# A change to a kernel

A Trainium2 kernel in raw Bass for eight cores. Each change is traced through the code before it is run; then its result is given, and at the end why.

## The inputs

From the reference program:

~~~python
D_MODEL = 1024
BATCH = 1
SEQ = 1024
DEPTH = 1
CHUNK = 64
N_META = 16
N_HEADS = 8
HEAD_DIM = 64
V_HEAD_DIM = 2 * HEAD_DIM
QK_COLS = N_HEADS * 2 * HEAD_DIM
ATTN_WIDTH = N_HEADS * V_HEAD_DIM
ROPE_DIMS = HEAD_DIM // 4
ROPE_THETA = 500000.0
Q_BLOCK = 128
NEG_INF = -1e30
CONV_WIDTH = D_MODEL
CONV_K = 31
SPLIT_IDX = [QK_COLS, 2 * QK_COLS, 2 * QK_COLS + ATTN_WIDTH,
             2 * QK_COLS + ATTN_WIDTH + 2 * CONV_WIDTH]
IN_COLS = 2 * QK_COLS + ATTN_WIDTH + 2 * CONV_WIDTH + 2 * D_MODEL
PEER_HEADS = 8
PEER_KEYS = 128
PEER_N = PEER_KEYS * PEER_KEYS
PEER_DKEY = 256
PEER_TOPK = 16
PEER_TOKEN_BLOCK = 128
LN_EPS = 1e-5
DEEPNORM_ALPHA = (2 * DEPTH) ** 0.25
DEEPNORM_BETA = (8 * DEPTH) ** -0.25
kernel_name = "hybrid_diffattn_conformer_peer_block"
~~~

The reference program's inputs, by name, type and shape, before any split over the cores:

~~~text
x: float32 [1, 1024, 1024]
meta: float32 [16, 1024]
ln_in_g: float32 [1024]
ln_in_b: float32 [1024]
w_in: float32 [1, 1024, 7168]
b_in: float32 [1, 7168]
lambda_q1: float32 [1, 64]
lambda_k1: float32 [1, 64]
lambda_q2: float32 [1, 64]
lambda_k2: float32 [1, 64]
subln_g: float32 [1, 128]
w_attn_proj: float32 [1, 1024, 1024]
dw_kernel: float32 [1, 31, 1024]
dw_bias: float32 [1, 1024]
conv_ln_g: float32 [1, 1024]
conv_ln_b: float32 [1, 1024]
w_conv_proj: float32 [1, 1024, 1024]
b_conv_proj: float32 [1, 1024]
w_out: float32 [1, 1024, 1024]
b_out: float32 [1, 1024]
ln1_g: float32 [1, 1024]
ln1_b: float32 [1, 1024]
peer_wq: float32 [1, 1024, 2048]
peer_subkeys: float32 [1, 8, 2, 128, 128]
peer_u: float32 [1, 16384, 1024]
peer_v: float32 [1, 16384, 1024]
ln2_g: float32 [1, 1024]
ln2_b: float32 [1, 1024]
~~~

## The kernel

This version passes the check below. Parts that the changes do not touch are left out, as marked.

~~~python
import math
import concourse.bass as bass
from concourse import mybir
F32 = mybir.dt.float32
F32R = mybir.dt.float32r
U32 = mybir.dt.uint32
ACT = mybir.ActivationFunctionType
ALU = mybir.AluOpType
AX = mybir.AxisListType
CORES = 8
P = 128
D = 1024
KD = D // P
T = 1024
M = 16
L = T + M
CHUNK = 64
HEADS = 8
HD = 64
ROT = HD // 8
TAPS = 31
PAD = TAPS - 1
# ... lines 23 to 25 left out
TILES = T // P + 1
BANK = 512
# ... lines 28 to 34 left out
META = PAD + T
# ... lines 36 to 64 left out
        self.raw, self.hi, self.lo, self.landed, self.made = [], [], [], [], []
# ... lines 66 to 80 left out
class Chain:
    def __init__(self, eng, sem):
        self.eng, self.sem, self.n = eng, sem, 0
    def mark(self, ins):
        ins.then_inc(self.sem, 1)
        self.n += 1
        return self.n
    def then(self, ins):
        self.eng.wait_ge(self.sem, self.mark(ins))
# ... lines 90 to 95 left out
def encoder_block(nc, A, out):
    def sem(name):
        return nc.alloc_semaphore(name=name)
    base = 16512
    def place(name, shape, at, dt=F32):
        return nc.alloc_sbuf_tensor_at(name, shape, dt, offset=base + at)
    KB = 1024
# ... lines 103 to 107 left out
    VA = KT + HALF * L * 4
    hT = place("hT", [P, 2, KD, COLS], X, F32R)
    hT_hi, hT_lo = hT[:, 0, :, :], hT[:, 1, :, :]
    kT = place("kT", [P, HALF, L], KT)
    v_sb = place("v_sb", [P, TILES, BANK], VA)
    W = VA + TILES * BANK * 4
    h_own = place("h_own", [P, D], W)
    UP = W + 4 * KB
    u_pad = place("u_pad", [P, KD, PAD + P], UP)
    YC = UP + KD * (PAD + P) * 4
    y_conv = place("y_conv", [P, KD, P], YC)
    MK = YC + 4 * KB
    kmask = place("kmask", [P, L], MK, F32R)
    PR = MK + L * 4
# ... lines 122 to 131 left out
    SM = QT + 6 * KB + 64
# ... lines 133 to 149 left out
    zT_hi, zT_lo = (x[:, :, 704:704 + P] for x in (hT_hi, hT_lo))
# ... lines 151 to 154 left out
    z = place("z", [P, KD, P], YC)
    o_sq = place("o_sq", [P, 2, HALF, P], YC)
# ... lines 157 to 167 left out
    h1T_hi = place("h1T_hi", [P, KD, P], TAIL + 4 * KB, F32R)
    h1T_lo = place("h1T_lo", [P, KD, P], TAIL + 8 * KB, F32R)
# ... lines 170 to 174 left out
    h1T = place("h1T", [P, KD, P], X + 44 * KB)
# ... lines 176 to 195 left out
    at = SM
    def small(name, shape, dt=F32):
        nonlocal at
        n = 4
        for x in shape[1:]:
            n *= x
        h = place(name, shape, at, dt)
        at += (n + 31) // 32 * 32
        return h
    cos_t = small("cos_t", [P, TILES, ROT])
    sin_t = small("sin_t", [P, TILES, ROT])
# ... lines 207 to 215 stand in the diff
    sub_g = small("sub_g", [P, 2])
    stats = small("stats", [P, 2, 6])
    mv = small("mv", [P, 2, 2])
    std = small("std", [P, 2, 2])
    negmax = small("negmax", [P, 2])
    sums = small("sums", [P, 2, 2])
    rr = small("rr", [P, 2, 2])
    o_ms = small("o_ms", [P, 5, HEADS])
    iota = small("iota", [P, KEYS])
    eps = small("eps", [P, 1])
    ln_sum = small("ln_sum", [P, 2, 3])
    PS = nc.alloc_psum_tensor("ps", [P, 8, BANK], F32)
    raw_in = [sem(f"raw_in{j}") for j in range(SLOTS)]
    hi_made, lo_made, used = sem("hi_made"), sem("lo_made"), sem("used")
    first_in, rope_in, mask_in, param_in = sem("first_in"), sem("rope_in"), sem("mask_in"), sem("param_in")
    qkb_in, vb_in = sem("qkb_in"), sem("vb_in")
    x_first = [sem("x_first0"), sem("x_first1")]
    x_in = [sem("x_in0"), sem("x_in1")]
    x_used, ln_var, ln_std, ln_xn = sem("x_used"), sem("ln_var"), sem("ln_std"), sem("ln_xn")
    ln_tr, ln_hi, ln_lo = sem("ln_tr"), sem("ln_hi"), sem("ln_lo")
    chain, act_chain, eps_set = sem("chain"), sem("act_chain"), sem("eps_set")
# ... lines 237 to 243 stand in the diff
    y_tr, y_ev, y_var, y_std, y_hat = (sem("y_" + x) for x in ("tr", "ev", "var", "std", "hat"))
    z_tr, z_s, z_hi, z_lo = (sem("z_" + x) for x in ("tr", "s", "hi", "lo"))
    tgb_in, cdb_in, ga_ev, ga_th = (sem(x) for x in ("tgb_in", "cdb_in", "ga_ev", "ga_th"))
    o_small, o_var, o_std, o_norm = (sem("o_" + x) for x in ("small", "var", "std", "norm"))
    o_biased = sem("o_biased")
    o_tr, o_hi, o_lo = (sem("o_" + x) for x in ("tr", "hi", "lo"))
    m_done, m_tr, m_hi, m_lo, m_late = (sem("m_" + x) for x in ("done", "tr", "hi", "lo", "late"))
    o_late = sem("o_late")
    ln1_in, r_var, r_std, h1_done = (sem(x) for x in ("ln1_in", "r_var", "r_std", "h1_done"))
    h_tr, h_hi, h_lo, h_all = (sem("h_" + x) for x in ("tr", "hi", "lo", "all"))
    sub_in = sem("sub_in")
    qy_ev, qy_tr, qy_tev, qy_s, qy_sev = (sem("qy_" + x) for x in ("ev", "tr", "tev", "s", "sev"))
    cv_found, cv_exp, picked, p_tr, p_ev = (sem(x) for x in ("cv_found", "cv_exp", "picked", "p_tr", "p_ev"))
    ge, g_mm, g_ev = (sem(x) for x in ("ge", "g_mm", "g_ev"))
    hot_dve, hot_act, hot_bare = (sem(x) for x in ("hot_dve", "hot_act", "hot_bare"))
    vt, cf_done, ch, cl = sem("vt"), sem("cf_done"), sem("ch"), sem("cl")
    ln2_in, f_first, f_var, f_std = (sem(x) for x in ("ln2_in", "f_first", "f_var", "f_std"))
    f_done, f_out = sem("f_done"), sem("f_out")
# ... lines 262 to 271 left out
    def hi(i):
        return part_slot[ring.hi[i]][:, :]
    def lo(i):
        return part_slot[ring.lo[i]][:, :]
# ... lines 276 to 281 left out
    W_AT = [(5, j * P) for j in range(4)] + [(6, P + j * P) for j in range(3)] + [(5, 0), (5, P)]
    W_RUNS = [(0, 4), (4, 3), (7, 2)]
    AHEAD = (2, 2)
    FILL = 7
    def fill_bank(g):
        return FILL if g < len(FILL_GROUPS) - 1 else 4
    def half_tiles(bank, f, n=P):
        return PS[:, bank, :].rearrange("p (k c) -> p k c", k=4)[:, :, 0:n]
    LN_ROWS = [P] * 8 + [PAD + M]
    def ln_cols(j):
# ... lines 292 to 297 stand in the diff
        return b % 3 != 2
    def batch_count(b):
        return len([x for x in range(b + 1) if scaled_by_act(x) == scaled_by_act(b)])
    def fused(x):
        return x % 8 in (3, 6)
# ... lines 303 to 306 left out
    def qkv_done(eng, half, u):
        first = qkv_first(half)
        if u == 0:
            eng.wait_ge(used, first + 4)
        elif u == TILES:
            eng.wait_ge(used, first + 8)
        elif u == 2 * TILES:
# ... lines 314 to 319 stand in the diff
        @block.sync
        def _(sp):
            sp.dma_start(xin[:, 0, :], A["x"][0]).then_inc(x_first[0], 16)
            for dst, src in ((ln_g[:, :], row(A["ln_in_g"])), (ln_b[:, :], row(A["ln_in_b"])),
                             (identity[:, :], A["identity"])):
                sp.dma_start(dst, src).then_inc(first_in, 16)
# ... lines 326 to 337 left out
            for f in range(2):
                w = slice(f * BANK, f * BANK + BANK)
# ... lines 340 to 343 left out
        def _(pool):
            for dst, src in ((cos_t[:, :, :], A["rope_cos"]), (sin_t[:, :, :], A["rope_sin"])):
                pool.dma_start(dst, src).then_inc(rope_in, 16)
            for j in range(2, TILES):
# ... lines 348 to 350 left out
                else:
                    pool.dma_start(xin[0:PAD + M, j % 2, :], A["halo_meta"]).then_inc(x_in[j % 2], 16)
                if j == 2:
                    pool.dma_start(qk_bias[:, :], row(A["qk_bias"][0])).then_inc(qkb_in, 16)
            for dst, src in ((mask_raw[:, :], A["kmask"]), (qsel_raw[:, :], A["qsel"])):
                pool.dma_start(dst, src).then_inc(mask_in, 16)
            for dst, src in ((chan[:, :, :], A["chan"]), (taps[:, :, :], A["taps"]), (hmask[:, :], A["hmask"]),
# ... lines 358 to 360 left out
                pool.dma_start(dst, src).then_inc(param_in, 16)
# ... lines 362 to 364 left out
            def bias_rows(dst, name, halves, count):
                for g, half_row in zip(halves, dst):
                    pool.dma_start(half_row[:, :], row(A[name][g * BANK:g * BANK + BANK])).then_inc(count, 16)
            bias_rows(tg, "gate_bias", range(4), tgb_in)
            for dst, name, count in ((cd, "b_conv_proj", cdb_in), (v_bias, "v_bias", vb_in), (out_bias, "b_out", ln1_in),
                                     (ln1_g, "ln1_g", ln1_in), (ln1_b, "ln1_b", ln1_in)):
                bias_rows(dst, name, range(2), count)
# ... lines 372 to 374 left out
        def _(pe):
            def three(dst, w_hi, w_lo, x_hi, x_lo, first, last):
# ... lines 377 to 379 left out
            def project(dst, x_hi, x_lo, first_chunk, quarters=range(4), halves=None):
                for q in quarters:
# ... lines 382 to 385 left out
                    for e in range(2):
                        k = 2 * q + e
                        w = slice(e * BANK, e * BANK + BANK)
                        ins = three(dst, x_hi[:, k, :], x_lo[:, k, :], hi(c)[:, w], lo(c)[:, w], k == 0, k == KD - 1)
                    ins.then_inc(used, 1)
            def whole(dst, xs, c, first, last):
                pe.wait_ge(raw_in[ring.raw[c]], ring.landed[c])
                for e in range(2):
                    ins = nc.tensor.matmul(dst, xs[e], raw(c)[:, e * BANK:e * BANK + BANK], start=first and e == 0,
                                           stop=last and e == 1)
                ins.then_inc(used, 1)
            def turn_half(src, f, banks, done, count):
                pe.wait_ge(done, f + 1)
                for k in range(4):
                    ins = nc.tensor.transpose(PS[:, banks[f], k * P:k * P + P],
                                              src[:, (4 * f + k) * P:(4 * f + k + 1) * P], identity[:, :])
                ins.then_inc(count, 1)
            def turn(src, banks, count):
                for f in range(2):
                    for k in range(4):
                        ins = nc.tensor.transpose(PS[:, banks[f], k * P:k * P + P],
                                                  src[:, (4 * f + k) * P:(4 * f + k + 1) * P], identity[:, :])
                    ins.then_inc(count, 1)
            def turn_ln(j):
                n = LN_ROWS[j]
                src = h_own[:, :] if j == 0 else xn[:, j % 2, :]
# ... lines 412 to 414 left out
                for f in range(2):
                    for k in range(4):
                        ins = nc.tensor.transpose(PS[:, ln_bank(f), k * P:k * P + n],
                                                  src[0:n, (4 * f + k) * P:(4 * f + k + 1) * P], identity[0:n, 0:n])
                    ins.then_inc(ln_tr, 1)
            pe.wait_ge(first_in, 48)
            def glu_piece(x):
# ... lines 422 to 426 left out
                both = PS[:, FILL, 0:2 * n].rearrange("p (s t) -> p s t", s=2)
                for k in range(KD):
                    w = slice(k * P, k * P + P)
                    if k == KD - 1:
                        nc.tensor.matmul(PS[:, FILL, 0:n], lo(c)[:, w], hT_hi[:, k, 0:n], start=False, stop=False)
                    ins = nc.tensor.matmul(both, hi(c)[:, w], hT[:, :, k, 0:n], start=k == 0, stop=k == KD - 1)
                    if k < KD - 1:
                        nc.tensor.matmul(PS[:, FILL, 0:n], lo(c)[:, w], hT_hi[:, k, 0:n], start=False, stop=False)
                ins.then_inc(used, 1)
            own_hi, own_lo = (x[:, :, OWN:OWN + P] for x in (hT_hi, hT_lo))
            def branch_piece(x):
                g, q = divmod(x, 4)
                conv = FILL_GROUPS[g][0] == "conv"
                if g == len(FILL_GROUPS) - 1:
                    pe.wait_ge(at_ex, 4 * HALF)
                elif g and q == 0:
                    pe.wait_ge(ga_ev, g)
                if conv and q == 0:
# ... lines 445 to 457 stand in the diff
                for q in range(4):
                    c = first + q
                    pe.wait_ge(lo_made, ring.made[c])
# ... lines 461 to 466 stand in the diff
                        ins.then_inc(used, 1)
                if not one:
                    ins.then_inc(pj, 1)
            def turn_qk(half, u):
                _, n = tile_cols(unit_tile(u))
                pe.wait_ge(qk_rope, half * 10 + u + 1)
                if u >= 2:
                    pe.wait_ge(tk_ev, half * 10 + u - 1)
# ... lines 475 to 477 left out
                ins.then_inc(tk, 1)
            def scores(half, h):
                g = half * HALF + h
                def run(m, i, at, last):
                    r = slice(m * HD, m * HD + HD)
                    c, n = KEY_RUNS[m][i]
                    if at == 0:
# ... lines 485 to 493 left out
                for i in range(2):
                    for at in range(2):
                        for m in range(2):
                            run(m, i, at, at_s if m == 0 and i == 1 and at == 1 else None)
# ... lines 498 to 500 left out
            def turn_weights(half, h, runs):
# ... lines 502 to 506 left out
                for b in runs:
# ... lines 508 to 510 left out
                    for j in range(j0, j0 + count):
                        n = P if j < TILES - 1 else M
                        bank, at = W_AT[j]
                        ins = nc.tensor.transpose(PS[0:n, bank, at:at + P], prob[:, 1, j * P:j * P + n],
                                                  identity[:, :])
                    ins.then_inc(at_tr, 1)
            def sum_values(half, h):
                g = half * HALF + h
                for j in range(TILES):
                    if j == 0:
                        pe.wait_ge(at_wt, 3 * g + 2)
                    elif j == W_RUNS[2][0]:
                        pe.wait_ge(at_wt, 3 * g + 3)
                    n = P if j < TILES - 1 else M
                    ins = nc.tensor.matmul(PS[:, 6, 0:P], wT[0:n, j, :], v_sb[0:n, j, h * P:h * P + P],
# ... lines 526 to 528 left out
            for half in range(2):
# ... lines 530 to 534 left out
                for u in range(2 * TILES + 1):
# ... lines 536 to 539 left out
                    qkv_unit(half, u)
                    if half == 1 and u == 2 * TILES - 1:
                        pe.wait_ge(conv_done, 2 * (TAPS - 1))
                        pe.wait_ge(at_oev, HALF)
                        pe.wait_ge(glu_copied, 2 * KD)
# ... lines 545 to 556 stand in the diff
                    turn(y_tok, (5, 6), z_tr)
                fill = branch_piece if half else glu_piece
                ahead = AHEAD[half]
                for x in range(ahead):
                    fill(x)
# ... lines 562 to 584 left out
            def early(dst, x_hi, x_lo, first_chunk, first, last):
                for e in range(2):
                    c = first_chunk + e
                    pe.wait_ge(lo_made, ring.made[c])
                    for y in range(2):
                        k, w = 2 * e + y, slice(y * BANK, y * BANK + BANK)
                        ins = three(dst, x_hi[:, k, :], x_lo[:, k, :], hi(c)[:, w], lo(c)[:, w], first and k == 0,
                                    last and k == 3)
                    ins.then_inc(used, 1)
            def late(dst, x, first_chunk, first, last):
                for e in range(2):
                    whole(dst, [x[:, 2 * e + y, :] for y in range(2)], first_chunk + e, first and e == 0, last and e == 1)
# ... lines 597 to 657 left out
            for i in range(C_V - C_U):
# ... lines 659 to 676 left out
                elif i >= COEFS and i - COEFS in (0, 2):
# ... lines 678 to 680 left out
            def second(i, f):
# ... lines 682 to 684 left out
                w = slice(f * BANK, f * BANK + BANK)
                return three(PS[:, 4 + f, :], c_hi[:, b % 2, j, :], c_lo[:, b % 2, j, :], hi(c)[:, w], lo(c)[:, w],
# ... lines 687 to 700 left out
        def _(act):
            made = 0
            def high(upto):
                nonlocal made
                for i in range(made, min(upto, CHUNKS)):
                    if i in WHOLE:
                        continue
# ... lines 708 to 710 left out
                    nc.scalar.activation(hi(i), raw(i), ACT.Copy).then_inc(hi_made, 1)
                made = max(made, min(upto, CHUNKS))
            c = Chain(act, act_chain)
            def ln_moments(j):
# ... lines 715 to 719 left out
                nc.scalar.activation(mv[0:n, u, 0:1], total, ACT.Copy, scale=1.0 / D)
                c.then(nc.scalar.activation(shift, total, ACT.Copy, scale=-1.0 / D))
                c.then(nc.scalar.activation(xn[0:n, u, :], xin[0:n, u, :], ACT.Square, bias=shift, accum_out=square))
                nc.scalar.activation(std[0:n, u, 1:2], square, ACT.Sqrt, bias=eps[0:n, :],
                                     scale=1.0 / D).then_inc(ln_std, 1)
            def root(j):
                act.wait_ge(ln_var, j + 1)
                n, u = LN_ROWS[j], j % 2
                nc.scalar.activation(std[0:n, u, 1:2], std[0:n, u, 0:1], ACT.Sqrt).then_inc(ln_std, 1)
            def high_ln(j):
# ... lines 730 to 737 stand in the diff
                    act.wait_ge(turned, f + 1)
                    nc.scalar.activation(dst[:, 4 * f:4 * f + 4, :], half_tiles(banks[f], f), ACT.Copy,
                                         scale=scale).then_inc(count, 1)
            def glu_out(j):
# ... lines 742 to 745 left out
            def tap_products(upto):
                nonlocal taken
                for x in range(taken, min(upto, 2 * TAPS)):
                    if fused(x):
                        continue
# ... lines 751 to 753 left out
                    for y in range(4):
                        j = 4 * q + y
                        src = u_pad[:, j, k:k + P]
                        if k == 0:
                            ins = nc.scalar.activation(y_conv[:, j, :], src, ACT.Identity, bias=chan[:, 2, j:j + 1],
                                                       scale=taps[:, j, 0:1])
                        else:
                            ins = nc.scalar.activation(prod[q][:, y, :], src, ACT.Copy, scale=taps[:, j, k:k + 1])
# ... lines 762 to 771 left out
            def qk_copy(half, u):
                c0, n = tile_cols(unit_tile(u))
                act.wait_ge(tk, half * 10 + u + 1)
                src = half_tiles(4 + u % 2, 0, n)
                if u == 0:
                    nc.scalar.activation(qT[:, :, :], src, ACT.Copy, scale=HD ** -0.5).then_inc(tk_ev, 1)
                else:
                    nc.scalar.activation(kT[:, :, c0 - OWN:c0 - OWN + n], src, ACT.Copy).then_inc(tk_ev, 1)
            def v_copy(half, u):
# ... lines 781 to 787 stand in the diff
                    act.wait_ge(at_mx, 2 * g + 2)
                    act.wait_ge(at_mix, g)
                    if g >= 2:
                        act.wait_ge(at_rr, g - 1)
                else:
                    act.wait_ge(at_tr, 3 * g)
                nc.scalar.activation(prob[:, m, :], S[m], ACT.Exp, bias=negmax[:, m:m + 1],
                                     accum_out=sums[:, g % 2, m:m + 1]).then_inc(at_ex, 1)
            def weights_copy(g, runs):
                for b in runs:
                    j0, count = W_RUNS[b]
                    act.wait_ge(at_tr, 3 * g + b + 1)
                    bank, at = W_AT[j0]
                    full = count if b < 2 else count - 1
                    ins = nc.scalar.activation(wT[:, j0:j0 + full, :].rearrange("p j t -> p (j t)"),
                                               PS[:, bank, at:at + full * P], ACT.Copy)
                    if b == 2:
                        bank, at = W_AT[TILES - 1]
                        ins = nc.scalar.activation(wT[0:M, TILES - 1, :], PS[0:M, bank, at:at + P], ACT.Copy)
# ... lines 807 to 816 left out
            for half in range(2):
# ... lines 818 to 822 left out
                for u in range(2 * TILES + 1):
# ... lines 824 to 835 left out
                    if half == 1 and u == 2 * TILES:
                        for f in range(2):
                            act.wait_ge(y_tr, f + 1)
                            nc.scalar.activation(y_tok[:, f * BANK:f * BANK + BANK], PS[:, 6 + f, :],
                                                 ACT.Copy).then_inc(y_ev, 1)
# ... lines 841 to 844 left out
                    elif u == TILES + 2:
                        act.wait_ge(mask_in, 32)
                        nc.scalar.activation(kmask[:, :], mask_raw[:, :], ACT.Copy).then_inc(mask_made, 1)
                        nc.scalar.activation(qsel[:, :], qsel_raw[:, :], ACT.Copy).then_inc(mask_made, 1)
# ... lines 849 to 858 left out
                if half:
                    for f in range(2):
                        act.wait_ge(z_tr, f + 1)
                        for k in range(4 * f, 4 * f + 4):
                            ins = nc.scalar.activation(z[:, k, :], PS[:, 5 + f, (k % 4) * P:(k % 4 + 1) * P], ACT.Silu,
                                                       bias=chan[:, 4, k:k + 1], scale=chan[:, 3, k:k + 1])
                        ins.then_inc(z_s, 1)
                for h in range(HALF):
# ... lines 867 to 880 left out
                    elif h == 0:
                        act.wait_ge(used, C_FILL)
                        for f in range(2):
                            act.wait_ge(z_s, f + 1)
                            nc.scalar.activation(zT_hi[:, 4 * f:4 * f + 4, :], z[:, 4 * f:4 * f + 4, :],
                                                 ACT.Copy).then_inc(z_hi, 1)
# ... lines 887 to 891 left out
                    nc.scalar.activation(o_all[:, g, :], PS[:, 6, 0:P], ACT.Copy, scale=rr[:, g % 2, 0:1]).then_inc(at_oev, 1)
# ... lines 893 to 901 left out
            nc.scalar.activation(oT_late[:, :, :], half_tiles(7, 1), ACT.Copy, scale=sub_g[:, 1:2]).then_inc(o_late, 1)
# ... lines 903 to 908 left out
            nc.scalar.activation(mT_late[:, :, :], half_tiles(3, 1), ACT.Copy, scale=0.5).then_inc(m_late, 1)
# ... lines 910 to 913 left out
            def query_copy(g):
# ... lines 915 to 917 left out
                nc.scalar.activation(q_tok[:, g % 2, :], PS[:, g % 2, :], ACT.Copy).then_inc(qy_ev, 1)
            def turned_copy(g):
# ... lines 920 to 922 left out
                nc.scalar.activation(qyT[:, g % 2, :, :], half_tiles(2 + g % 2, 0), ACT.Copy).then_inc(qy_tev, 1)
            def score_copy(g):
                act.wait_ge(qy_s, g + 1)
                nc.scalar.activation(s[:, 4 * g:4 * g + 4, :], half_tiles(4 + g % 2, 0), ACT.Copy).then_inc(qy_sev, 1)
            for g in range(4):
                high(C_QUERY + 4 * g + 8)
                if g == 0:
                    act.wait_ge(h_lo, 2)
                    nc.scalar.activation(h1T[:, :, :], PS[:, 6:8, :].rearrange("p f (k t) -> p (f k) t", t=P),
                                         ACT.Copy).then_inc(h_all, 1)
# ... lines 933 to 944 left out
            def gate_copy(b):
                act.wait_ge(g_mm, b + 1)
                t = BATCH * b
                nc.scalar.activation(gate_tab[:, :, t:t + BATCH], PS[:, b % 2, :].rearrange("p (t a) -> p a t", t=BATCH),
                                     ACT.Copy).then_inc(g_ev, 1)
            def high_coef(b):
# ... lines 951 to 953 left out
                nc.scalar.activation(c_hi[:, b % 2, :, :], gate_tab[:, 4 * b:4 * b + 4, :], ACT.Copy).then_inc(ch, 1)
            for i in range(C_V - C_U):
# ... lines 956 to 966 left out
                elif i == SEARCH + 24:
                    act.wait_ge(cv_found, 1)
                    nc.scalar.activation(pick[:, 2, :, :], pick[:, 2, :, :], ACT.Exp).then_inc(cv_exp, 1)
                elif i == PICKS:
                    act.wait_ge(p_tr, 1)
                    nc.scalar.activation(picks[:, :, :].rearrange("p j t -> p (j t)"), PS[:, 2, 0:3 * P],
                                         ACT.Copy).then_inc(p_ev, 1)
                elif i in (COEFS + 2, COEFS + 5):
# ... lines 975 to 986 left out
        def _(dve):
            c = Chain(dve, chain)
            made = 0
            def low(upto):
                nonlocal made
                for i in range(made, min(upto, CHUNKS)):
                    if i in WHOLE:
                        continue
                    dve.wait_ge(hi_made, ring.made[i])
                    nc.vector.tensor_tensor(lo(i), raw(i), hi(i).bitcast(F32),
                                            ALU.subtract).then_inc(lo_made, 1)
# ... lines 998 to 1002 left out
            def variance(n, u, count):
                c.then(nc.vector.bn_aggr(mv[0:n, u, :], stats[0:n, :, :].rearrange("p a b -> p (a b)")))
                nc.vector.tensor_scalar(std[0:n, u, 0:1], mv[0:n, u, 1:2], LN_EPS, None, ALU.add).then_inc(count, 1)
            def norm(j):
                n, u = LN_ROWS[j], j % 2
                dst = h_own[:, :] if j == 0 else xn[0:n, u, :]
# ... lines 1009 to 1015 left out
                nc.vector.scalar_tensor_tensor(dst, xin[0:n, u, :], mv[0:n, u, 0:1], ln_g[0:n, :], ALU.subtract,
# ... lines 1017 to 1019 left out
                dve.wait_ge(x_used, j + 1)
                nc.vector.scalar_tensor_tensor(dst, dst, std[0:n, u, 1:2], ln_b[0:n, :], ALU.mult,
                                               ALU.add).then_inc(ln_xn, 1)
            def low_ln(j):
# ... lines 1024 to 1032 stand in the diff
                    k = slice(4 * f, 4 * f + 4)
                    dve.wait_ge(high_made, f + 1)
                    nc.vector.scalar_tensor_tensor(dst[:, k, :], half_tiles(banks[f], f), scale,
                                                   high_part[:, k, :].bitcast(F32), ALU.mult,
                                                   ALU.subtract).then_inc(count, 1)
            def glu_add(x):
# ... lines 1039 to 1042 left out
                dst = (glu_a if value else glu_t)[:, j % 2, :]
# ... lines 1044 to 1048 left out
                nc.vector.scalar_tensor_tensor(dst, glu_parts[:, 0, :], chan[:, 1 - value, j:j + 1],
                                               glu_parts[:, 1, :], ALU.add, ALU.add).then_inc(glu_sum, 1)
            def glu_mix(j):
                dve.wait_ge(glu_ev, j + 1)
                dve.wait_ge(glu_sum, 2 * j + 2)
                nc.vector.scalar_tensor_tensor(u_pad[:, j, :], glu_t[:, j % 2, :], 1.0, glu_a[:, j % 2, :], ALU.add,
                                               ALU.mult).then_inc(u_done, 1)
            taken = 2
            def add_taps(upto):
                nonlocal taken
                for x in range(taken, min(upto, 2 * TAPS)):
# ... lines 1060 to 1062 left out
                    if fused(x):
                        for j in range(4 * q, 4 * q + 4):
                            ins = nc.vector.scalar_tensor_tensor(y_conv[:, j, :], u_pad[:, j, k:k + P],
                                                                 taps[:, j, k:k + 1], y_conv[:, j, :], ALU.mult,
                                                                 ALU.add)
                    else:
                        dve.wait_ge(tap_done, len([z for z in range(x + 1) if not fused(z)]))
                        y = y_conv[:, 4 * q:4 * q + 4, :]
                        ins = nc.vector.tensor_tensor(y, y, prod[q][:, :, :], ALU.add)
# ... lines 1072 to 1077 stand in the diff
            low(2)
            norm(1)
            low(4)
            def qk_out(half, u):
                t = unit_tile(u)
                _, n = tile_cols(t)
                done = half * 10 + u
                qkv_done(dve, half, u)
                if u >= 2:
# ... lines 1087 to 1093 stand in the diff
                r1, r2 = xm[:, :, 0:ROT], xm[:, :, ROT:2 * ROT]
                cs, sn = (y[0:n, t, :].unsqueeze(1).to_broadcast([n, 8, ROT]) for y in (cos_t, sin_t))
                for j, (a, b) in enumerate(((r1, cs), (r2, sn), (r2, cs), (r1, sn))):
                    ins = nc.vector.tensor_tensor(rot[0:n, j, :, :], a, b, ALU.mult)
                c.then(ins)
                nc.vector.tensor_tensor(r1, rot[0:n, 0, :, :], rot[0:n, 1, :, :], ALU.subtract)
                nc.vector.tensor_tensor(r2, rot[0:n, 2, :, :], rot[0:n, 3, :, :], ALU.add).then_inc(qk_rope, 1)
# ... lines 1101 to 1105 left out
            def mix(half, h):
# ... lines 1107 to 1114 left out
                nc.vector.scalar_tensor_tensor(prob[:, 1, :], prob[:, 1, :], rr[:, g % 2, 1:2], prob[:, 0, :],
                                               ALU.mult, ALU.add).then_inc(at_mix, 1)
            def branch_add(x):
                kind, g = FILL_GROUPS[x]
                dst = tg[g] if kind == "gate" else cd[g]
# ... lines 1120 to 1122 left out
                nc.vector.tensor_tensor(dst[:, :], PS[:, fill_bank(x), :], dst[:, :], ALU.add).then_inc(ga_ev, 1)
            def mean_squares(f):
                hs = slice(f * HALF, f * HALF + HALF)
# ... lines 1126 to 1128 left out
                nc.vector.scalar_tensor_tensor(o2, v_bias[f][:, :], lam[:, 4:5], o2, ALU.mult,
                                               ALU.add).then_inc(o_biased, 1)
# ... lines 1131 to 1133 left out
                nc.vector.tensor_reduce(o_ms[:, 0, hs], o_sq[:, 0, :, :], AX.X, ALU.add)
                dve.wait_ge(o_small, f + 1)
                c.then(nc.vector.tensor_reduce(o_ms[:, 3, hs], o_sq[:, 1, :, :], AX.X, ALU.add))
            for half in range(2):
                first = qkv_first(half)
                fill = C_FILL if half else C_GLU
                if half == 1:
                    dve.wait_ge(u_done, KD)
                    nc.vector.tensor_tensor(u_pad[:, :, 0:PAD], u_pad[:, :, 0:PAD],
                                            hmask[:, :].unsqueeze(1).to_broadcast([P, KD, PAD]),
# ... lines 1144 to 1149 left out
                for u in range(2 * TILES + 1):
# ... lines 1151 to 1164 left out
                    if half == 1 and u == 2 * TILES:
# ... lines 1166 to 1169 left out
                        nc.vector.tensor_scalar(y_tok[:, :], y_tok[:, :], mv[:, 0, 0:1], std[:, 0, 1:2], ALU.subtract,
                                                ALU.mult).then_inc(y_hat, 1)
                if half == 0:
                    dve.wait_ge(param_in, 9 * 16)
                    c.then(nc.vector.tensor_tensor(lamp[:, :, :], lamv[:, 0:4:2, :], lamv[:, 1:4:2, :], ALU.mult))
                    nc.vector.tensor_reduce(lam[:, 0:2], lamp[:, :, :], AX.X, ALU.add).then_inc(lam_sum, 1)
                    nc.vector.tensor_scalar(taps[:, :, :], taps[:, :, :], 0.5, None, ALU.mult).then_inc(halved, 1)
                    nc.vector.tensor_scalar(sub_g[:, 1:2], sub_g[:, 0:1], 1.0 - LAM_INIT, None, ALU.mult)
                    dve.wait_ge(lam_exp, 1)
                    c.then(nc.vector.tensor_tensor(lam[:, 2:3], lam[:, 0:1], lam[:, 1:2], ALU.subtract))
# ... lines 1180 to 1185 stand in the diff
                low(fill + 3)
                if half == 0:
                    glu_add(1)
                low(fill + 4)
                mix(half, 0)
                for h in range(HALF):
# ... lines 1192 to 1202 left out
                    if half == 1 and h == 0:
                        for f in range(2):
                            k = slice(4 * f, 4 * f + 4)
                            dve.wait_ge(z_hi, f + 1)
                            nc.vector.tensor_tensor(zT_lo[:, k, :], z[:, k, :], zT_hi[:, k, :].bitcast(F32),
                                                    ALU.subtract).then_inc(z_lo, 1)
                    if half == 1 and h == 1:
                        mean_squares(0)
                    if half == 1 and h == 2:
                        dve.wait_ge(ln1_in, 96)
                        for f in range(2):
                            w = slice(f * BANK, f * BANK + BANK)
                            nc.vector.scalar_tensor_tensor(h_own[:, w], h_own[:, w], ALPHA, out_bias[f][:, :], ALU.mult,
                                                           ALU.add).then_inc(halved, 1)
# ... lines 1217 to 1228 left out
            nc.vector.tensor_scalar(o_ms[:, 0, :], o_ms[:, 0, :], 1.0 / P, LN_EPS, ALU.mult, ALU.add)
            c.then(nc.vector.tensor_scalar(o_ms[:, 4, :], o_ms[:, 2, :], -1.0, 1.0, ALU.mult, ALU.add))
            nc.vector.scalar_tensor_tensor(o_ms[:, 1, :], o_ms[:, 3, :], 1.0 / P, o_ms[:, 2, :], ALU.mult, ALU.mult)
            c.then(nc.vector.tensor_tensor(o_ms[:, 0, :], o_ms[:, 0, :], o_ms[:, 4, :], ALU.mult))
            nc.vector.tensor_tensor(o_ms[:, 1, :], o_ms[:, 1, :], o_ms[:, 0, :], ALU.add).then_inc(o_var, 1)
            c.then(nc.vector.scalar_tensor_tensor(o_ms[:, 4, :], o_ms[:, 2, :], 2.0 ** -70, o_ms[:, 4, :], ALU.mult,
                                                  ALU.add))
# ... lines 1236 to 1255 left out
            for f in range(2):
# ... lines 1257 to 1260 left out
                nc.vector.tensor_tensor(merged[:, w], merged[:, w], cd[f][:, :], ALU.add).then_inc(m_done, 1)
# ... lines 1262 to 1275 left out
            for f in range(2):
# ... lines 1277 to 1282 left out
                nc.vector.scalar_tensor_tensor(h1[:, w], res[:, w], std[:, 0, 1:2], ln1_b[f][:, :], ALU.mult,
                                               ALU.add).then_inc(h1_done, 1)
# ... lines 1285 to 1304 left out
            def search(x):
# ... lines 1306 to 1327 left out
                elif x == 21:
                    nc.vector.tensor_tensor(pick[:, 2, :, :], cv[:, :, :], cv[:, :, 0:1].to_broadcast([P, HEADS, K]),
                                            ALU.subtract).then_inc(cv_found, 1)
# ... lines 1331 to 1369 left out
            def coef(b):
                dve.wait_ge(vt, b + 1)
                g4 = gate_tab[:, 4 * b:4 * b + 4, :]
                nc.vector.tensor_tensor(g4, half_tiles(2 + b % 2, 0), g4, ALU.mult).then_inc(cf_done, 1)
            def low_coef(b):
                dve.wait_ge(ch, b + 1)
                nc.vector.tensor_tensor(c_lo[:, b % 2, :, :], gate_tab[:, 4 * b:4 * b + 4, :],
                                        c_hi[:, b % 2, :, :].bitcast(F32), ALU.subtract).then_inc(cl, 1)
# ... lines 1378 to 1411 left out
            for f in range(2):
# ... lines 1413 to 1418 left out
                nc.vector.scalar_tensor_tensor(final[:, w], final[:, w], std[:, 0, 1:2], ln2_b[:, w], ALU.mult,
                                               ALU.add).then_inc(f_done, 1)
# ... lines 1421 to 1437 left out
    for half in range(2):
# ... lines 1439 to 1475 left out
        before = flat[core * P - PAD:core * P] if core else np.concatenate([meta[:PAD - M], meta])
# ... lines 1477 to 1504 left out
~~~

## The check

Each version is built for the chip and then run in the instruction-level simulator with its race detector on. The run must end, and the outputs must be finite and agree with the reference within bounds. A version can fail by a data race, a semaphore race, a deadlock, NaN or inf, wrong values, a read of memory that it has not written, or a refusal by the build. The simulator fills memory that was never written with NaN and refuses most reads of bytes that still belong to an earlier tile.

## Change 1, to the kernel above

~~~diff
--- before.py
+++ after.py
@@ -207,9 +207,10 @@
     taps = small("taps", [P, KD, TAPS])
     hmask = small("hmask", [P, PAD])
     lamv = small("lamv", [P, 4, HD])
-    lamp = small("lamp", [P, 2, HD])
     qsel = small("qsel", [P, P], F32R)
-    qsel_raw = small("qsel_raw", [P, P])
+    metaT = small("metaT", [P, KD, 3 * M], F32R)
+    lamp = place("lamp", [P, 2, HD], PR + 4 * KB)
+    qsel_raw = place("qsel_raw", [P, P], YC + 3200)
     at = TAIL + 13 * KB + 512
     chan = small("chan", [P, 5, KD])
     lam = small("lam", [P, 6])
@@ -237,7 +238,7 @@
     halved, mask_made, lam_sum, lam_exp = sem("halved"), sem("mask_made"), sem("lam_sum"), sem("lam_exp")
     glu_copied, glu_sum, glu_ev, u_done, u_masked = sem("glu_copied"), sem("glu_sum"), sem("glu_ev"), sem("u_done"), sem("u_masked")
     tap_done, conv_done = sem("tap_done"), sem("conv_done")
-    pj, qk_ev, qk_rope, tk, tk_ev, v_ev = (sem(x) for x in ("pj", "qk_ev", "qk_rope", "tk", "tk_ev", "v_ev"))
+    pj, qk_ev, qk_rope, tk, tk_ev, v_ev, v_meta = (sem(x) for x in ("pj", "qk_ev", "qk_rope", "tk", "tk_ev", "v_ev", "v_meta"))
     at_s, at_mx, at_ex, at_rr, at_mix = (sem("at_" + x) for x in ("s", "mx", "ex", "rr", "mix"))
     at_rest = sem("at_rest")
     at_tr, at_wt, at_o, at_oev = (sem("at_" + x) for x in ("tr", "wt", "o", "oev"))
@@ -292,6 +293,8 @@
         if j < TILES - 1:
             return [(0, P, OWN + j * P)]
         return [(0, PAD, 0), (PAD, M, META)]
+    def meta_part(j, c0):
+        return j == TILES - 1 and c0 == META
     def ln_bank(f):
         return 6 + f
     def scaled_by_act(b):
@@ -314,6 +317,8 @@
             eng.wait_ge(used, first + 12)
         else:
             eng.wait_ge(pj, half * 16 + (u if u < TILES else u - 1))
+    def unit_bank(u):
+        return 5 if u == 2 * TILES else u % 4
     def unit_tile(u):
         return 0 if u == 0 else (u - 1) % TILES
     with nc.Block() as block:
@@ -445,13 +450,23 @@
                     pe.wait_ge(z_lo, 2)
                 project(PS[:, fill_bank(g), :], zT_hi if conv else own_hi, zT_lo if conv else own_lo, C_FILL + 4 * g,
                         [q])
+            def stacked(bank, k, w_hi, w_lo):
+                both, high_rows = metaT[:, k, :], metaT[:, k, 0:M]
+                if k == KD - 1:
+                    nc.tensor.matmul(PS[0:M, bank, :], high_rows, w_lo, start=False, stop=False)
+                ins = nc.tensor.matmul(PS[0:3 * M, bank, :], both, w_hi, start=k == 0, stop=k == KD - 1)
+                if k < KD - 1:
+                    ins = nc.tensor.matmul(PS[0:M, bank, :], high_rows, w_lo, start=False, stop=False)
+                return ins
             def qkv_unit(half, u):
                 t = unit_tile(u)
                 c0, n = tile_cols(t)
-                bank = u % 4
+                bank = unit_bank(u)
                 first = qkv_first(half) + (0 if u == 0 else 4 if u <= TILES else 8)
                 one = u in (0, TILES, 2 * TILES)
-                if u >= 4 + 10:
+                if u == 2 * TILES:
+                    pe.wait_ge(tk_ev, (half + 1) * 10)
+                elif u >= 4 + 10:
                     pe.wait_ge(v_ev, half * TILES + u - 13)
                 elif u >= 4:
                     pe.wait_ge(qk_ev, half * 10 + u - 3)
@@ -461,6 +476,9 @@
                     for e in range(2):
                         k = 2 * q + e
                         w = slice(e * BANK, e * BANK + BANK)
+                        if t == TILES - 1:
+                            ins = stacked(bank, k, hi(c)[:, w], lo(c)[:, w])
+                            continue
                         ins = three(PS[0:n, bank, :], hT_hi[:, k, c0:c0 + n], hT_lo[:, k, c0:c0 + n],
                                     hi(c)[:, w], lo(c)[:, w], k == 0, k == KD - 1)
                     if one:
@@ -545,12 +563,12 @@
                         turn(y_conv[:, :, :].rearrange("p k t -> p (k t)"), (6, 7), y_tr)
                     if 1 <= u <= 10:
                         turn_qk(half, u - 1)
-                pe.wait_ge(v_ev, (half + 1) * TILES)
-                pe.wait_ge(tk_ev, (half + 1) * 10)
+                pe.wait_ge(v_ev, (half + 1) * TILES - 1)
                 if half == 0:
                     pe.wait_ge(ln_lo, 2 * TILES)
                     pe.wait_ge(mask_made, 2)
                 scores(half, 0)
+                pe.wait_ge(v_ev, (half + 1) * TILES)
                 if half == 1:
                     pe.wait_ge(y_ev, 2)
                     pe.wait_ge(y_hat, 1)
@@ -730,8 +748,8 @@
                 for f in range(2):
                     act.wait_ge(ln_tr, 2 * j + f + 1)
                     for r0, n, c0 in ln_cols(j):
-                        ins = nc.scalar.activation(hT_hi[:, 4 * f:4 * f + 4, c0:c0 + n],
-                                                   half_tiles(ln_bank(f), f)[:, :, r0:r0 + n], ACT.Copy)
+                        dst = metaT[:, 4 * f:4 * f + 4, 0:M] if meta_part(j, c0) else hT_hi[:, 4 * f:4 * f + 4, c0:c0 + n]
+                        ins = nc.scalar.activation(dst, half_tiles(ln_bank(f), f)[:, :, r0:r0 + n], ACT.Copy)
                     ins.then_inc(ln_hi, 1)
             def high_turned(dst, banks, turned, count, scale=1.0, halves=range(2)):
                 for f in halves:
@@ -781,7 +799,8 @@
                 t = unit_tile(u)
                 _, n = tile_cols(t)
                 qkv_done(act, half, u)
-                nc.scalar.activation(v_sb[0:n, t, :], PS[0:n, u % 4, :], ACT.Copy).then_inc(v_ev, 1)
+                nc.scalar.activation(v_sb[0:n, t, :], PS[0:n, unit_bank(u), :],
+                                     ACT.Copy).then_inc(v_meta if t == TILES - 1 else v_ev, 1)
             def exp_map(half, h, m):
                 g = half * HALF + h
                 if m == 0:
@@ -1024,9 +1043,12 @@
                 for f in range(2):
                     dve.wait_ge(ln_hi, 2 * j + f + 1)
                     for r0, n, c0 in ln_cols(j):
-                        ins = nc.vector.tensor_tensor(hT_lo[:, 4 * f:4 * f + 4, c0:c0 + n],
-                                                      half_tiles(ln_bank(f), f)[:, :, r0:r0 + n],
-                                                      hT_hi[:, 4 * f:4 * f + 4, c0:c0 + n].bitcast(F32), ALU.subtract)
+                        ks = slice(4 * f, 4 * f + 4)
+                        src, dst = hT_hi[:, ks, c0:c0 + n], hT_lo[:, ks, c0:c0 + n]
+                        if meta_part(j, c0):
+                            src, dst = metaT[:, ks, 0:M], metaT[:, ks, 2 * M:3 * M]
+                        ins = nc.vector.tensor_tensor(dst, half_tiles(ln_bank(f), f)[:, :, r0:r0 + n],
+                                                      src.bitcast(F32), ALU.subtract)
                     ins.then_inc(ln_lo, 1)
             def low_turned(dst, high_part, banks, high_made, count, scale, halves=range(2)):
                 for f in halves:
@@ -1072,6 +1094,7 @@
                     ins.then_inc(conv_done, 1)
                 taken = max(taken, min(upto, 2 * TAPS))
             nc.vector.memset(eps[:, :], LN_EPS).then_inc(eps_set, 1)
+            nc.vector.memset(metaT[:, :, M:2 * M].bitcast(F32), 0.0)
             norm(0)
             low(1)
             low_ln(0)
@@ -1087,7 +1110,11 @@
                     dve.wait_ge(tk, done - 1)
                 bias = qk_bias[0:n, (0 if u == 0 else BANK):(BANK if u == 0 else D)]
                 x = k_tok[0:n, u % 2, :]
-                nc.vector.tensor_tensor(x, PS[0:n, u % 4, :], bias, ALU.add).then_inc(qk_ev, 1)
+                if t == TILES - 1:
+                    c.then(nc.vector.tensor_tensor(x, PS[0:n, u % 4, :], bias, ALU.add))
+                    nc.vector.tensor_tensor(x, PS[2 * M:3 * M, u % 4, :], x, ALU.add).then_inc(qk_ev, 1)
+                else:
+                    nc.vector.tensor_tensor(x, PS[0:n, u % 4, :], bias, ALU.add).then_inc(qk_ev, 1)
                 dve.wait_ge(qk_ev, done + 1)
                 dve.wait_ge(qk_rope, done)
                 xm = x.rearrange("p (x d) -> p x d", d=HD)
@@ -1180,6 +1207,9 @@
                     c.then(nc.vector.tensor_scalar(lam[:, 3:4], lam[:, 2:3], LAM_INIT, None, ALU.add))
                     nc.vector.tensor_scalar(lam[:, 5:6], lam[:, 3:4], -1.0, None, ALU.mult)
                     c.then(nc.vector.tensor_scalar(lam[:, 4:5], lam[:, 3:4], -1.0, 1.0, ALU.mult, ALU.add))
+                dve.wait_ge(v_meta, half + 1)
+                v_rest = v_sb[0:M, TILES - 1, :]
+                nc.vector.tensor_tensor(v_rest, PS[2 * M:3 * M, unit_bank(2 * TILES), :], v_rest, ALU.add).then_inc(v_ev, 1)
                 maxima(half, 0)
                 if half == 0:
                     glu_add(0)
~~~

### Trace

1. Hunks in order.
 - Allocation: `lamp` and `qsel_raw` leave the small area. `metaT` [P, 8, 48] F32R enters it, `lamp` goes to PR + 4 KB and `qsel_raw` to YC + 3200.
 - Semaphore `v_meta` is added.
 - `meta_part(j, c0)` is true for j = 8, c0 = META = 1054.
 - `unit_bank(u)` gives bank 5 for u = 18, else u % 4.
 - PE: `stacked`, the waits of `qkv_unit`, and the end-of-half waits.
 - ACT: `high_ln` writes metaT columns 0:16, and `v_copy` uses `unit_bank` and `v_meta`.
 - DVE: `low_ln` writes metaT columns 32:48, a memset covers columns 16:32, `qk_out` adds a second piece, and a `v_rest` add comes before `maxima(half, 0)`.

2. Space. Removed: lamp 2·64·4 = 512 bytes and qsel_raw 512 bytes, 1024 in all. Added: metaT 8·48·4 = 1536 bytes. Net growth is 512 bytes in the small area, which ends before `at = TAIL + 13 * KB + 512` restarts at another address. Names declared after that restart do not move. The bases `TAIL` and `QT` are in left-out lines, so the total cannot be formed; growth is small.

3. `qsel_raw` at YC + 3200 is 512 bytes, ending at YC + 3712, inside y_conv (YC to YC + 4096) and z. In y_conv, j = 6 spans 3072 to 3584 and j = 7 spans 3584 to 4096. Is y_conv written before qsel is copied? qsel_raw is loaded by the pool DMA with mask_in, and read by ACT at half 0, u == TILES + 2 = 11 (`act.wait_ge(mask_in, 32)`). y_conv's first writer is ACT at k == 0 in `tap_products`, on the same in-order queue. It needs u_pad, which glu makes after the half 0 units (`glu_piece` is issued after the u loop), and `halved`, set after the half 0 loop. So the write follows the read by the whole attention start. Other tenants of YC, such as ln data, are in left-out lines 122 to 174. The offset 3200 looks chosen to clear something below it, but that cannot be seen.

4. `lamp` at PR + 4 KB is 512 bytes. PR is presumably prob: L·4 = 4160 bytes per map, so prob[:,0,:] spans PR to PR + 4160 and prob[:,1,:] begins there. lamp would span PR + 4096 to PR + 4608, overlapping the tail of map 0 and the head of map 1. DVE writes lamp at the end of the half 0 u loop, before `mix(half, 0)`. ACT's exp of map 0 writes prob[:,0,:] after `act.wait_ge(at_mx, ...)`, and at_mx comes from `maxima(half, 0)`, issued on DVE after lamp. lamp's last reader is the reduce with `.then_inc(lam_sum, 1)`. ACT must wait on lam_sum to produce lam_exp, and DVE waits for `lam_exp` before maxima. So the reduce has completed before any at_mx. Earlier tenants of PR + 4 KB (mask_raw, xn, xin perhaps) are in left-out lines; ACT reads kmask's raw at u = 11, and DVE reaches lamp after unit 18's neighbours. The order closes if the tenant is one of those, because DVE has waited on later events: qk_out for u = 10 only reaches tk and qk_rope. Does DVE order itself after ACT's read at u = 11? `param_in` does not. In `lam_exp` lies only a later wait. lamp's first write stands before that, so a mask_raw at PR would be unordered by the printed lines; its place is left out and cannot be decided.

5. metaT rows. Columns 0:16 hold hi, 16:32 zero, 32:48 lo. The matmul with stationary 48 columns writes PS[0:48]: rows 0:16 = hi·w_hi, rows 32:48 = lo·w_hi. `high_rows` adds hi·w_lo into rows 0:16. That is the three products. Rows 32:48 start at partition 32, a legal quadrant start.

6. Accumulation flags. k = 0: `both` has start=True, clearing the bits over quadrants 0 and 1 of the bank, then rows 0:16 accumulate. k = 7: the w_lo product comes first with start=False, stop=False, then `both` with stop=True. The last instruction covers all 48 rows. In the k < 7 case `ins` is the w_lo product, the later one, so `used` increments on the last. For q = 3, e = 1, k = 7, ins is `both`, last again. The `continue` skips only the inner body, and `if one: ins.then_inc(used, 1)` stands where? The diff shows `if one:` after the three(...) call at the e loop's level or outer. Its context line sits at 20 spaces, the inner e loop body having 24, so it is in the q loop and `continue` does not skip it.

7. The memset of metaT writes through `bitcast(F32)` while matmul reads F32R. Zero is exactly representable, and a builder check on who produced F32R data is not printed. The lo writes go to metaT as F32R, as hT_lo did. A rounding check on the bitcast memset is unknown builder behaviour, so nothing rests on it.

8. Is the memset ordered with PE? It precedes low_ln(8) on the DVE queue, and the reading waits for `ln_lo`. DVE is in order; many instructions stand between, with chained waits. The race detector needs an order by completion: ln_lo's increment is on a later DVE instruction, and in-order completion on the strict FIFO covers it. `eps` memset before it keeps its own increment.

9. `high_ln`: for j = 8, the two row pieces are (0, 30, 0) and (30, 16, 1054). The second goes to metaT[:, 4f:4f+4, 0:16]. `low_ln` reads the same and writes 32:48. hT columns 1054 onward are now unwritten: who reads them? glu_piece reads `hT[:, :, k, 0:n]`; n is hidden, and it covers PAD + P = 158 columns by u_pad's shape. own is 30 to 158. tile_cols(8) was the other reader, replaced by `stacked`. c0 and n for t = 8 still index kT: c0 − OWN = 1024, n = 16. Closed.

10. Unit 9 (t = 8, K) uses bank 1; unit 18 uses bank 5. PE before unit 18 waits `tk_ev ≥ (half+1)*10`, so the transposes in banks 4 and 5 (turn_qk for units 0 to 9, last u − 1 = 9 in bank 5) have been evacuated. Bank 5 at half 1 also had y work: `turn(y_conv, (6, 7))` uses 6 and 7, and z_tr uses (5, 6) later. The wait on v_ev now precedes `turn(y_tok, (5, 6))`: `pe.wait_ge(v_ev, (half + 1) * TILES)` after scores. Bank 5 is safe there in half 1. At half 1's beginning bank 5 held half 0's weights (W_AT banks 5 and 6), copied before at_o; turn_qk in 4/5 used that already. In half 0 glu uses FILL = 7.

11. v_ev counts. Per half, TILES − 1 = 8 ACT increments for units 10 to 17, then one DVE increment: 9 per half. In `qkv_unit`, u ≥ 14 waits `half*9 + u − 13`: u = 17 waits 4, and the old u = 18 wait of 5 is replaced. In half 1 the base of 9 includes DVE's half 0 add. Two engines increment v_ev: can a value be met by different increments? Half 0's ninth needs v_meta 1, which ACT issues after its eight copies in order, so it is ordered after them. Half 1's first ACT copy, unit 10, follows PE's unit 10, which follows PE's wait for v_ev ≥ 9. Every wait's set is unique. Scores wait for 8, freeing banks 0 to 3.

12. Does scores touch bank 5? S banks are 0 to 4. After scores PE waits v_ev 9, which needs DVE to reach v_rest. DVE before that waits param_in, lam_exp and v_meta. lam_exp is ACT's, made in left-out lines before or after its half 0 loop and already awaited before maxima. v_rest precedes maxima(0), which needs scores' at_s; PE issues scores without it. No cycle: ACT's v_copy(18) waits `qkv_done` at u = 18, used ≥ first + 12. In half 1 DVE reaches v_rest after y_hat, which depends on y_ev from ACT, and y_tr from PE before u = 18 or so. No cycle appears.

13. The remaining readers: `sum_values` uses v_sb[0:M, 8] after PE has waited v_ev 9, so v_rest is seen. `v_rest` adds PS[32:48] and v_sb[0:16]: one PSUM input, one SBUF input. The quadrant hang rule concerns two SBUF inputs; here only one is SBUF. The output starts in quadrant 0 with a PSUM input in quadrant 1, legal starts with 16 partitions. Likewise in `qk_out` x is read in place, after `c.then` has waited for it.

14. Bank collisions. In `qk_out` u = 9, qk_ev is incremented only by the second add, so PE reuses bank 1 at u = 13 only after both (`qk_ev ≥ half*10 + 10`). DVE reading bank 5 at v_rest against ACT: v_copy completed through v_meta. PE's next write to bank 5 waits v_ev 9. Units 10 to 17 run in banks 2, 3, 0, 1; closed.

15. Does the loop's u = 18 placement meet turn_qk(9) before the tk_ev wait? turn_qk(u − 1) for u up to 10 is issued at u ≤ 10, and ACT's qk_copy(9) needs only tk 10, ahead of v_copy(18). In half 1 the wait is 20; tk_ev then reaches 20. No deadlock.

16. Weighing. Arithmetic, flags, counts and orders close. The riskiest accesses are the two overlays, `lamp` on PR + 4 KB and `qsel_raw` on YC + 3200, whose earlier tenants lie in left-out lines. Ranked first would be a data race there. The printed lines give lamp's later order through `dve.wait_ge(lam_exp, 1)`. The forecast is a pass, with the overlays as the residue.

Verdict before the run: it passes the check (chance of passing: 69 in 100).

### Result

The version passed the check. It also gave the right result on a Trainium2 chip.

## Why change 1 passed

A near version read memory that it had not written, or went out of bounds:

~~~text
RuntimeError: Attempt to read data for sbuf tensor metaT_180 (id: 137) accessed memory that's potentially conflicting with
  - meta_gap_181 (line 101, 
~~~

From that version to this one:

~~~diff
--- before.py
+++ after.py
@@ -209,7 +209,5 @@
     lamv = small("lamv", [P, 4, HD])
     qsel = small("qsel", [P, P], F32R)
-    metaT_at = at
     metaT = small("metaT", [P, KD, 3 * M], F32R)
-    meta_gap = place("meta_gap", [P, KD, 3 * M], metaT_at)
     lamp = place("lamp", [P, 2, HD], PR + 4 * KB)
     qsel_raw = place("qsel_raw", [P, P], YC + 3200)
@@ -1097,5 +1095,5 @@
                 taken = max(taken, min(upto, 2 * TAPS))
             nc.vector.memset(eps[:, :], LN_EPS).then_inc(eps_set, 1)
-            nc.vector.memset(meta_gap[:, :, M:2 * M], 0.0)
+            nc.vector.memset(metaT[:, :, M:2 * M].bitcast(F32), 0.0)
             norm(0)
             low(1)
~~~

The change stacks the meta rows: `stacked` reads all 48 columns of `metaT[:, k, :]`. Copies in `high_ln` fill 0:16 and `low_ln` fills 32:48, so 16:32 has no writer but one line: `nc.vector.memset(metaT[:, :, M:2 * M].bitcast(F32), 0.0)`. The products of those columns land in PSUM rows 16:32, which no printed line reads; the zeros serve to make the bytes written, under the tensor PE reads.

The near version allocates `meta_gap` with `place(..., metaT_at)` over the same bytes and sends the memset to `meta_gap[:, :, M:2 * M]`. The message says a read of `metaT` meets bytes "potentially conflicting with" `meta_gap`; it names both tensors but not the reading instruction, likely the matmul on `both`. The rule comes from the check's text and the message: most reads of bytes that another tensor wrote last are refused. The same bytes would hold zero, so harm on a chip is unlikely, but not run.

For values, quadrant 1 holds lo·w_hi in rows 32:48, and DVE adds it after `dve.wait_ge(v_meta, half + 1)` for V and after `c.then` for K.

The trace in hindsight. The forecast was right. Steps 5 to 8 carry it: three products, flags, zero columns and their order. Step 16 instead ranks the `lamp` and `qsel_raw` overlays riskiest, and no step asks under which tensor name columns 16:32 are written; step 7 quotes the bitcast only for its dtype.

One false detail, step 4: "qk_out for u = 10". Counts of 10 per half (`half * 10 + u`) make the last `qk_out` u = 9; u = 10 is the first V unit.

Left-out lines carry step 4's earlier tenant of PR, step 8's "the reading waits for `ln_lo`" before unit 9, and step 12's score banks. The pass settles, for the check, the bitcast memset and both overlays.

To carry over. When a change lets an instruction read a padded operand whole, check that every column, filler included, is written before the read, and through the tensor being read rather than another one placed over the same bytes.
